# A change to a kernel

A Trainium2 kernel in Tile. Each change is traced through the code before it is run; then its result is given, and at the end why.

## The inputs

From the reference program:

~~~python
D_MODEL = 1024
BATCH = 1
SEQ = 512
DEPTH = 2
GRID_W = 64
CTX_LEN = 256
NORM_EPS = 1e-6
N_MOD = 6
POOL_WINDOWS = (2, 4, 8, 16)
POOL_GROUP = 64
POOL_WIDTH = POOL_GROUP * len(POOL_WINDOWS)
N_HEADS = 8
N_KV_HEADS = 2
HEAD_DIM = 64
Q_PER_KV = N_HEADS // N_KV_HEADS
ATTN_WIDTH = N_HEADS * HEAD_DIM
KV_WIDTH = N_KV_HEADS * HEAD_DIM
Q_BLOCK = 128
ROPE_THETA = 10000.0
HG_HEADS = 4
HG_DK = 64
HG_DV = 64
HG_WIDTH = HG_HEADS * HG_DK
HG_CHUNK = 16
D_FF = ((8 * D_MODEL + 3 * 256 - 1) // (3 * 256)) * 256
IN_SIZES = (POOL_WIDTH,
            ATTN_WIDTH, KV_WIDTH, KV_WIDTH,
            HG_WIDTH, HG_WIDTH,
            HG_WIDTH, HG_WIDTH,
            HG_WIDTH,
            D_MODEL, D_MODEL, D_MODEL)
IN_WIDTH = sum(IN_SIZES)
IN_SPLITS = tuple(int(s) for s in np.cumsum(IN_SIZES)[:-1])
kernel_name = "hybrid_pool_gqa_hgrn2_dit_trunk"
_drawn_inputs = setup_inputs
def setup_inputs(seed: int = 0) -> dict:
    key = jax.random.key(seed)
    ks = jax.random.split(key, 24)
    f32 = jnp.float32
    nrm = lambda k, shape, s: jax.random.normal(k, shape, f32) * s
    return {
        'x': nrm(ks[0], (BATCH, SEQ, D_MODEL), 1.0),
        'c': nrm(ks[1], (BATCH, D_MODEL), 1.0),
        'ctx': nrm(ks[2], (BATCH, CTX_LEN, D_MODEL), 1.0),
        'c_ctx': nrm(ks[3], (D_MODEL,), 1.0),
        'w_ada': nrm(ks[4], (DEPTH, D_MODEL, N_MOD * D_MODEL), 0.5 * D_MODEL ** -0.5),
        'b_ada': nrm(ks[5], (DEPTH, N_MOD * D_MODEL), 0.01),
        'norm1_w': 1.0 + nrm(ks[6], (DEPTH, D_MODEL), 0.02),
        'w_in': nrm(ks[7], (DEPTH, D_MODEL, IN_WIDTH), D_MODEL ** -0.5),
        'pool_w': nrm(ks[8], (DEPTH, len(POOL_WINDOWS), POOL_GROUP, POOL_GROUP), POOL_GROUP ** -0.5),
        'pool_scale': 1.0 + nrm(ks[9], (DEPTH, POOL_WIDTH), 0.1),
        'q_norm_w': 1.0 + nrm(ks[10], (DEPTH, HEAD_DIM), 0.02),
        'k_norm_w': 1.0 + nrm(ks[11], (DEPTH, HEAD_DIM), 0.02),
        'hg_lb_logits': nrm(ks[12], (DEPTH, 2, HG_WIDTH), 0.5),
        'hg_norm_w': 1.0 + nrm(ks[13], (DEPTH, HG_DV), 0.02),
        'w_branch_pool': nrm(ks[14], (DEPTH, POOL_WIDTH, D_MODEL), POOL_WIDTH ** -0.5),
        'w_branch_attn': nrm(ks[15], (DEPTH, ATTN_WIDTH, D_MODEL), ATTN_WIDTH ** -0.5),
        'w_branch_hg': nrm(ks[16], (DEPTH, HG_WIDTH, D_MODEL), HG_WIDTH ** -0.5),
        'w_out': nrm(ks[17], (DEPTH, D_MODEL, D_MODEL), D_MODEL ** -0.5),
        'norm2_w': 1.0 + nrm(ks[18], (DEPTH, D_MODEL), 0.02),
        'w_ffn_in': nrm(ks[19], (DEPTH, D_MODEL, 2 * D_FF), D_MODEL ** -0.5),
        'w_ffn_out': nrm(ks[20], (DEPTH, D_FF, D_MODEL), D_FF ** -0.5),
    }
def setup_inputs(seed=0):
    import zlib
    import numpy as np
    out = dict(_drawn_inputs(seed))
    spreads = {}
    factors = {'ctx': 5.298,
     'b_ada': 3.652,
     'norm1_w': 6.532,
     'pool_scale': 2.673,
     'q_norm_w': 8.0,
     'k_norm_w': 8.0,
     'hg_norm_w': 8.0,
     'norm2_w': 6.79}
    for name, (base, spread) in spreads.items():
        noise = np.random.default_rng([zlib.crc32(name.encode()), seed]).standard_normal(out[name].shape)
        drawn = base * np.exp(spread * noise) if base else spread * noise
        out[name] = jnp.asarray(drawn.astype(out[name].dtype))
    for name, factor in factors.items():
        out[name] = (out[name] * factor).astype(out[name].dtype)
    return out
~~~

## The kernel

This version passes the check below. Parts that the changes do not touch are left out, as marked.

~~~python
from contextlib import ExitStack
import concourse.bass as bass
import concourse.tile as tile
from concourse import mybir
from concourse._compat import with_exitstack
F32 = mybir.dt.float32
F32R = mybir.dt.float32r
I32 = mybir.dt.int32
U8 = mybir.dt.uint8
AF = mybir.ActivationFunctionType
ALU = mybir.AluOpType
AX = mybir.AxisListType
PSUM = bass.MemoryType.PSUM
P = 128
SEQ = 512
CTX = 256
TOK = SEQ + CTX
D = 1024
KD = D // P
DEPTH = 2
NH = 8
NKV = 2
HD = 64
D_FF = 2816
NF = D_FF // P
FPARTS = ((0, 8), (8, 7), (15, 7))
EPS = 1e-6
# ... lines 28 to 34 stand in the diff
    ps = a.ap[0][0]
    return bass.AP(
        tensor=a.tensor,
        offset=a.offset + p0 * ps + off,
        ap=[[ps, n]] + [list(x) for x in dims],
    )
@with_exitstack
def trunk_kernel(ctx: ExitStack, tc: tile.TileContext, io):
    nc = tc.nc
    cst = ctx.enter_context(tc.tile_pool(name="cst", bufs=1))
    pg = ctx.enter_context(tc.tile_pool(name="pg", bufs=NG))
    pw = ctx.enter_context(tc.tile_pool(name="pw", bufs=1))
    pt = ctx.enter_context(tc.tile_pool(name="pt", bufs=1))
    ps = ctx.enter_context(tc.tile_pool(name="ps", bufs=1, space=PSUM))
    dr = ctx.enter_context(tc.tile_pool(name="dr", bufs=1, space=bass.MemoryType.DRAM))
# ... lines 50 to 64 stand in the diff
        return t
    xt = []
    for i in range(KD // 2):
        t = gt(f"x0_{i}")
        nc.sync.dma_start(t, io["xT"][:, 2 * i : 2 * i + 2, :])
        xt.append(t)
    cvec = const("cvec", [P, KD, 2])
    b_ada = const("b_ada", [P, DEPTH, 48])
    normw = const("normw", [P, DEPTH, 2, KD])
    ident = const("ident", [P, P])
    lbl = const("lb", [P, DEPTH, 4])
    masks = cst.tile([P, 7, P], U8, name="masks_u8")
    mstage = pg.tile([P, 7, P], F32, tag="G", name="mstage", padded_shape=[P, 12, P])
    nc.gpsimd.dma_start(mstage, io["masks"])
# ... lines 79 to 89 stand in the diff
        x = pt.tile([P, n], F32, tag="rs_x", name="rs_x", bufs=3)
        y = pt.tile([P, n], I32, tag="rs_y", name="rs_y", bufs=3)
        t = pt.tile([P, n], F32, tag="rs_t", name="rs_t", bufs=3)
        nc.vector.tensor_scalar(x, ss, scale, EPS, ALU.mult, ALU.add)
        nc.vector.tensor_scalar(y, x.bitcast(I32), 1, None, ALU.logical_shift_right)
        nc.vector.tensor_scalar(y, y, -1.0, float(0x5F3759DF), ALU.mult, ALU.add)
        yf = y.bitcast(F32)
        for _ in range(3):
            nc.vector.scalar_tensor_tensor(t, yf, -0.5, yf, ALU.mult, ALU.mult)
# ... lines 99 to 144 stand in the diff
        sc = 8 if n == 0 else 32
        nc.vector.scalar_tensor_tensor(
            amul[l][:, n, 0:nvec, :],
            ada[l][:, 0:nvec, sc : sc + 8],
            1.0,
            normw[:, l, n, :].unsqueeze(1).to_broadcast([P, nvec, KD]),
            ALU.add,
            ALU.mult,
        )
    def xsl(x, d, a, b):
        return x[d // 2][:, d % 2, a:b]
    def norm(l, n, x, groups, h):
        for gi, (a, b) in enumerate(groups):
            w = b - a
            nt = w // P
            acc = t2("nacc", w)
            for d in range(KD):
                sq = acc if d == 0 else t2("nsq", w)
                nc.scalar.activation(sq, xsl(x, d, a, b), AF.Square)
                if d:
                    nc.vector.tensor_tensor(acc, acc, sq, ALU.add)
            tp = pm("nrm_t")
            for j in range(nt):
                nc.tensor.transpose(tp[:, j * P : (j + 1) * P], acc[:, j * P : (j + 1) * P], ident)
            ss = pt.tile([P, nt], F32, tag="nss", name="nss", bufs=2)
            nc.vector.tensor_reduce(ss, tp[:, :w].rearrange("p (j k) -> p j k", k=P), AX.X, ALU.add)
            r = rsqrt(ss, nt, 1.0 / D)
            rb = pm("nrm_b")
            for j in range(nt):
                nc.tensor.matmul(
                    rb[:, j * P : (j + 1) * P],
                    r[:, j : j + 1].to_broadcast([P, P]),
                    ident,
# ... lines 178 to 184 stand in the diff
                nc.vector.tensor_tensor(t, xsl(x, d, a, b), rb[:, :w], ALU.mult)
                nc.scalar.activation(
                    t,
                    t,
                    AF.Identity,
                    bias=ada[l][:, v, sh + d : sh + d + 1],
                    scale=amul[l][:, n, v, d : d + 1],
                )
                split(h[d][:, 0, a:b], h[d][:, 1, a:b], t)
    def split(hi, lo, src):
        nc.scalar.copy(hi, src)
        nc.vector.tensor_tensor(lo, src, hi.bitcast(F32), ALU.subtract)
    def load_w(src, kc, ncol=P):
        pad = [P, 1024 // ncol, ncol]
        hp = pad[1] // 2
        hi = pw.tile([P, kc, ncol], F32R, tag="wh", name="wh", bufs=3, padded_shape=pad)
        lo = pw.tile([P, kc, ncol], F32R, tag="wl", name="wl", bufs=3, padded_shape=pad)
        for k in range(0, kc, hp):
            n = min(hp, kc - k)
            raw = pw.tile([P, n, ncol], F32, tag="wr", name="wr", bufs=3, padded_shape=[P, hp, ncol])
# ... lines 205 to 227 stand in the diff
        return [(t[:, 0], t[:, 1]) for t in tiles]
    lbs = cst.tile([P, 2, 4], F32, name="lbs")
    def lower_bounds():
        m = pt.tile([P, 4], F32, tag="lbm", name="lbm")
        e = pt.tile([P, 2, 4], F32, tag="lbe", name="lbe")
        s = pt.tile([P, 4], F32, tag="lbsum", name="lbsum")
        nc.vector.tensor_tensor(m, lbl[:, 0], lbl[:, 1], ALU.max)
        nc.vector.tensor_tensor(e, lbl, m.unsqueeze(1).to_broadcast([P, 2, 4]), ALU.subtract)
        nc.scalar.activation(e, e, AF.Exp)
        nc.vector.tensor_tensor(s, e[:, 0], e[:, 1], ALU.add)
# ... lines 238 to 256 stand in the diff
                nc.sync.dma_start(xs[:, 2 * i : 2 * i + 2, :], x[i][:, :, :SEQ])
        def cm(i):
            return load_w(io["w_cm"][l, i], KD)
        hv = gt("hv", [P, 6, 256])
        vhl = gt("vhl", [P, 6, NKV, P], F32R)
        kab = [gt(f"kab{i}", [P, 2, TOK], F32R) for i in range(NKV)]
        def hg_proj(j):
            qd = gt("qd")
# ... lines 265 to 296 stand in the diff
                    km = t3("km")
                    nc.scalar.copy(
                        km[:, :qtok].rearrange("p (b q i) -> p b q i", q=2, i=m),
                        view(k2, 0, P, 0, [[2 * m, qtok // (2 * m)], [TOK + m, 2], [1, m]]),
                    )
                for c0, cn in chunk_sets:
                    o = pm("lv")
                    for c in range(c0, c0 + cn):
                        for hh in range(2):
                            r = slice(64 * hh, 64 * hh + 64)
                            tok = slice(c * P, (c + 1) * P)
                            if lev:
                                lhs = km[r, tok]
# ... lines 310 to 312 left out
                            else:
                                lhs = qd[r, 1, tok]
# ... lines 315 to 317 left out
                    src = o.rearrange("p (h c t) -> p h c t", h=2, c=4)[:, :, :cn]
                    dst = at[:, :, c0 : c0 + cn]
                    if lev:
                        mk = masks[:, lev - 1].unsqueeze(1).unsqueeze(1).to_broadcast([P, 2, cn, P])
                        nc.vector.copy_predicated(dst, mk, src)
                    else:
                        nc.scalar.copy(dst, src)
                if not lev:
                    continue
# ... lines 327 to 355 stand in the diff
            us = {}
            for c0, cn in ((4, 2), (0, 4)):
                o = pm("ktp")
                for a in range(2):
                    for c in range(c0, c0 + cn):
                        oo = (a * 4 + c - c0) * P
                        nc.tensor.transpose(o[:, oo : oo + P], k2[:, a, c * P : (c + 1) * P], ident)
                nc.scalar.copy(
# ... lines 364 to 377 left out
                for a, order in ((0, (4, 5, 0, 1, 2, 3)), (1, (5, 4, 3, 2, 1, 0))):
                    for i in range(5):
# ... lines 380 to 383 left out
                        for hh in range(2):
                            r = slice(64 * hh, 64 * hh + 64)
                            src = u_[r, oo + 64 * hh : oo + 64 * hh + 64]
                            dst = st[r, a, cnext, r]
                            if i == 0:
                                nc.vector.tensor_copy(dst, src)
# ... lines 390 to 396 stand in the diff
                w = cn * P
                o = po("hgo")
                for c in range(c0, c0 + cn):
                    oo = slice((c - c0) * P, (c - c0 + 1) * P)
# ... lines 401 to 412 left out
                    for hh in range(2):
                        nc.tensor.matmul(
                            o[64 * hh : 64 * hh + 64, oo],
                            hv[:, c, j * P + 64 * hh : j * P + 64 * hh + 64],
                            at[:, hh, c],
                            start=False,
                            stop=True,
# ... lines 420 to 426 stand in the diff
                    )
                sq = t2("hsq", 512)
                nc.scalar.activation(sq[:, :w], tp[:, :w], AF.Square)
                ss = pt.tile([P, 8], F32, tag="hss", name="hss", bufs=2)
                nc.vector.tensor_reduce(
                    ss[:, : 2 * cn], sq[:, :w].rearrange("p (c k) -> p c k", k=HD), AX.X, ALU.add
                )
                r = rsqrt(ss[:, : 2 * cn], 2 * cn, 1.0 / HD)
                on = t2("on", 512)
                nc.vector.tensor_tensor(
                    on[:, :w].rearrange("p (c k) -> p c k", k=HD),
                    tp[:, :w].rearrange("p (c k) -> p c k", k=HD),
# ... lines 439 to 456 stand in the diff
                )
                split(hgo[j][:, 0, s : s + w], hgo[j][:, 1, s : s + w], sg[:, s : s + w])
        def tm_weights(i):
            out = []
            for kp in range(2):
                hl = load_w(io["w_tm"][l, i, kp], 4, 256)
                out += [(hl[0][:, k], hl[1][:, k]) for k in range(4)]
            return out
        def tm(wts, t):
            o = pd("tm")
            for k in range(KD):
                for jj in range(3):
                    lhs = h[k][:, 1 if jj == 1 else 0, t * P : (t + 1) * P]
                    nc.tensor.matmul(
                        o[:, :256],
                        lhs,
                        wts[k][1 if jj == 2 else 0],
                        start=(k == 0 and jj == 0),
                        stop=(k == KD - 1 and jj == 2),
                    )
            return o
# ... lines 478 to 496 stand in the diff
            s = sq.rearrange("p (h a f i) -> p h a f i", h=nh, a=2, f=2)
            v5 = v.rearrange("p h (a f i) -> p h a f i", a=2, f=2)
            for f in range(2):
                sn = rsin[:, t].rearrange("p (a f i) -> p a f i", a=2, f=2)[:, :, f]
                nc.vector.tensor_tensor(
                    s[:, :, :, f], v5[:, :, :, 1 - f], sn.unsqueeze(1).to_broadcast([P, nh, 2, 16]), ALU.mult
                )
            nc.vector.tensor_tensor(v, v, rcos[:, t].unsqueeze(1).to_broadcast([P, nh, HD]), ALU.mult)
            nc.vector.tensor_tensor(v, v, sq.rearrange("p (h k) -> p h k", k=HD), ALU.add)
            return v
        def tm_hv():
            wts = tm_weights(0)
# ... lines 509 to 511 left out
        def tm_kv():
            wts = tm_weights(1)
            for t in (4, 5, 0, 1, 2, 3):
                o = tm(wts, t)
                vv = o[:, 128:256].rearrange("p (g k) -> p g k", g=NKV)
                nc.scalar.copy(vhl[:, t, :, 0:HD], vv)
                nc.vector.tensor_tensor(
                    vhl[:, t, :, HD:P], vv, vhl[:, t, :, 0:HD].bitcast(F32), ALU.subtract
                )
                kv = qk_norm(o[:, 0:128], NKV, t, 1)
                kh = pt.tile([P, NKV, 2, 2, HD], F32R, tag="kh", name="kh", bufs=2)
# ... lines 523 to 529 stand in the diff
                        nc.tensor.transpose(
                            tp[:, oo : oo + P],
                            kh[:, g, a].rearrange("p d k -> p (d k)").bitcast(F32),
                            ident,
                        )
                for g in range(NKV):
                    nc.scalar.copy(
                        kab[g][:, :, t * P : (t + 1) * P],
                        tp[:, g * 256 : g * 256 + 256].rearrange("p (a t) -> p a t", a=2),
                    )
        def tm_q(hq, qt):
            wts = tm_weights(2 + hq)
            for t in range(nqt):
                o = tm(wts, t)
# ... lines 544 to 550 stand in the diff
                        qh[:, hd].rearrange("p d k -> p (d k)").bitcast(F32),
                        ident,
                    )
                for i in range(2):
                    nc.scalar.copy(
                        qt[2 * hq + i][:, :, t * P : (t + 1) * P],
                        tp[:, i * 256 : (i + 1) * 256].rearrange("p (a t) -> p a t", a=2),
                    )
        def attn_pair(i, qt):
            a32 = t3("a32")
            for hh in range(2):
# ... lines 562 to 565 left out
                for t0, nt, k0, nk in units:
                    nkeys = nk * P
                    pts = [gt("ptp", [P, 2, 3, 256], F32R) for _ in range((nk + 2) // 3)]
                    for t in range(t0, t0 + nt):
                        s = pm("s")
                        lhs = qt[i][:, hh, t * P : (t + 1) * P]
                        for a in range(2):
# ... lines 573 to 576 left out
                            for oo, s0, s1 in rng:
                                nc.tensor.matmul(
                                    s[:, oo : oo + s1 - s0],
                                    lhs,
                                    kab[g][:, a, s0:s1],
                                    start=(a == 0),
                                    stop=(a == 1),
                                )
# ... lines 585 to 607 stand in the diff
                    for kt_ in range(nk):
                        for b in range(2):
                            nc.tensor.matmul(
                                o[:, :w],
                                vhl[:, k0 + kt_, g],
                                pts[kt_ // 3][:, b, kt_ % 3, :w],
                                start=(kt_ == 0 and b == 0),
                                stop=(kt_ == nk - 1 and b == 1),
                            )
                    r = slice(64 * hh, 64 * hh + 64)
                    dst = a32[r, t0 * P : t0 * P + w]
                    nc.scalar.copy(dst, o[64:128, :w])
                    nc.vector.tensor_tensor(dst, o[0:64, :w], dst, ALU.add)
            out = gt(f"ao{i}", dtype=F32R)
            split(out[:, 0, :qtok], out[:, 1, :qtok], a32[:, :qtok])
# ... lines 623 to 628 stand in the diff
                wd = SEQ + 16 if last else TOK + 32
                u, sa, sb = (
                    pg.tile([P, TOK + 32], F32, tag="G", name=n_, padded_shape=[P, 2 * TOK])
# ... lines 632 to 660 left out
                for (s, e), off in segs:
                    ii = slice(off + 8, off + 8 + e - s)
                    nc.vector.tensor_scalar(
# ... lines 664 to 667 left out
                        ALU.mult,
                    )
                    for p_, c_ in ((off + 8, 1), (off + e - s, 9)):
                        nc.vector.tensor_tensor(
                            sb[:, p_ : p_ + 8], sb[:, p_ : p_ + 8], prc[:, j, c_ : c_ + 8], ALU.mult
                        )
# ... lines 674 to 680 stand in the diff
                    )
# ... lines 682 to 725 stand in the diff
        for d in range(KD):
            yt = gt(f"y{d}", dtype=F32R)
            split(yt[:, 0, :qtok], yt[:, 1, :qtok], y32[d // 2][:, d % 2, :qtok])
            y.append(yt)
        x = []
        for i in range(KD // 2):
            t = gt(f"xr_{i}")
            if l == 0:
                nc.sync.dma_start(t, io["xT"][:, 2 * i : 2 * i + 2, :])
            else:
                nc.sync.dma_start(t[:, :, :SEQ], xs[:, 2 * i : 2 * i + 2, :])
            x.append(t)
# ... lines 738 to 778 stand in the diff
    c = {}
    c["ident"] = np.eye(P, dtype=f)
    i = np.arange(P)
    m = np.zeros((P, 7, P), f)
    for lev in range(7):
        b = 1 << lev
        m[:, lev] = (i[:, None] // (2 * b) == i[None] // (2 * b)) & (i[:, None] // b != i[None] // b)
# ... lines 786 to 798 left out
    for gi, w in enumerate(POOL_WINDOWS):
# ... lines 800 to 805 left out
def _layout(inp):
# ... lines 807 to 820 left out
    po, hq, zf, zb, hg, gp = 0, 8, 12, 14, 16, 18
# ... lines 822 to 839 left out
    pw = np.zeros((DEPTH, 2, P, P), np.float32)
    for gi in range(4):
# ... lines 842 to 850 left out
def kernel(**inputs):
# ... lines 852 to 856 left out
    io = {
        k: nc.dram_tensor(k + "_dram", v.shape, mybir.dt.from_np(v.dtype), kind="ExternalInput").ap()
        for k, v in arrays.items()
    }
    io["out"] = nc.dram_tensor("out_dram", (P, KD, SEQ), F32, kind="ExternalOutput").ap()
# ... lines 862 to 866 left out
~~~

## The check

Each version is built for the chip and then run in the instruction-level simulator with its race detector on. The run must end, and the outputs must be finite and agree with the reference within bounds. A version can fail by a data race, a semaphore race, a deadlock, NaN or inf, wrong values, a read of memory that it has not written, or a refusal by the build. The simulator fills memory that was never written with NaN and refuses most reads of bytes that still belong to an earlier tile. Tile gives a tile its slot at its first write; tiles of one tag take their slots in the order in which the code first writes them, while other ready work may be reordered; a deadlock over slots is found when the kernel is built.

## Change 1, to the kernel above

~~~diff
--- before.py
+++ after.py
@@ -28,7 +28,7 @@
 LAT = (0, SEQ)
 CT = (SEQ, TOK)
 N_CM = 34
-NG = 20
+NG = 21
 POOL_WINDOWS = (2, 4, 8, 16)
 def view(t, p0, n, off, dims):
     a = t[:]
@@ -50,15 +50,15 @@
     def gt(name, shape=(P, 2, TOK), dtype=F32):
         return pg.tile(list(shape), dtype, tag="G", name=name)
     def t2(name, n, dtype=F32):
-        return pt.tile([P, n], dtype, tag="t2", name=name, bufs=5, padded_shape=[P, 512])
+        return pt.tile([P, n], dtype, tag="t2", name=name, bufs=4, padded_shape=[P, 512])
     def t3(name):
         return pt.tile([P, TOK], F32, tag="t3", name=name, bufs=4)
     def pd(name):
-        return ps.tile([P, 512], F32, tag="d", name=name, bufs=3)
+        return ps.tile([P, 512], F32, tag="d", name=name, bufs=2)
     def pm(name):
         return ps.tile([P, 1024], F32, tag="m", name=name, bufs=2)
     def po(name):
-        return ps.tile([P, 512], F32, tag="o", name=name, bufs=1)
+        return ps.tile([P, 512], F32, tag="t", name=name, bufs=2)
     def const(name, shape, dtype=F32):
         t = cst.tile(list(shape), dtype, tag=name, name=name)
         nc.gpsimd.dma_start(t, io[name])
@@ -79,11 +79,9 @@
     nc.vector.tensor_copy(masks, mstage)
     rcos = const("rcos", [P, 4, HD])
     rsin = const("rsin", [P, 4, HD])
-    qkn = const("qkn", [P, DEPTH, 2, HD])
     hgn = const("hgn", [P, DEPTH])
     pscale = const("pscale", [P, DEPTH, 2])
     prc = const("prc", [P, 2, 17])
-    poolw = const("poolw", [P, DEPTH, 2, P])
     cs = cst.tile([P, KD, 2], F32, name="cs")
     nc.scalar.activation(cs, cvec, AF.Silu)
     def rsqrt(ss, n, scale):
@@ -99,46 +97,37 @@
             nc.vector.tensor_tensor(t, t, x, ALU.mult)
             nc.vector.scalar_tensor_tensor(yf, t, 1.5, yf, ALU.add, ALU.mult)
         return yf
-    def adaln(l, chunks, nvec):
-        for c in chunks:
-            for g in range(4):
-                cg = 4 * c + g
-                acc = [
-                    pt.tile([P, 256], F32, tag=f"acc{v}", name="acc", bufs=1) for v in range(nvec)
-                ]
-                for kh in range(4):
-                    w = pw.tile([P, 2, 256], F32, tag="wa", name="wa", bufs=2)
-                    nc.sync.dma_start(w, io["w_ada"][l, cg][:, kh * 512 : (kh + 1) * 512])
-                    for k in range(2):
-                        kk = 2 * kh + k
-                        for v in range(nvec):
-                            s = cs[:, kk, v : v + 1]
-                            if kk == 0:
-                                nc.vector.tensor_scalar(acc[v], w[:, k], s, None, ALU.mult)
-                            else:
-                                nc.vector.scalar_tensor_tensor(
-                                    acc[v], w[:, k], s, acc[v], ALU.mult, ALU.add
-                                )
-                tp = po("ada_t")
+    def ada_cg(l, cg, nvec):
+        acc = [pt.tile([P, 256], F32, tag=f"acc{v}", name="acc", bufs=1) for v in range(nvec)]
+        for kh in range(4):
+            w = pw.tile([P, 2, 256], F32, tag="wa", name="wa", bufs=2)
+            nc.sync.dma_start(w, io["w_ada"][l, cg][:, kh * 512 : (kh + 1) * 512])
+            for k in range(2):
+                kk = 2 * kh + k
                 for v in range(nvec):
-                    for j in range(2):
-                        b = 2 * v + j
-                        nc.tensor.transpose(
-                            tp[:, b * P : (b + 1) * P], acc[v][:, j * P : (j + 1) * P], ident
-                        )
-                nc.vector.tensor_reduce(
-                    ada[l][:, 0:nvec, 2 * cg : 2 * cg + 2],
-                    tp[:, : nvec * 256].rearrange("p (v j k) -> p v j k", v=nvec, j=2),
-                    AX.X,
-                    ALU.add,
-                )
-            sl = slice(8 * c, 8 * c + 8)
-            nc.vector.tensor_tensor(
-                ada[l][:, 0:nvec, sl],
-                ada[l][:, 0:nvec, sl],
-                b_ada[:, l, sl].unsqueeze(1).to_broadcast([P, nvec, 8]),
-                ALU.add,
-            )
+                    s = cs[:, kk, v : v + 1]
+                    if kk == 0:
+                        nc.vector.tensor_scalar(acc[v], w[:, k], s, None, ALU.mult)
+                    else:
+                        nc.vector.scalar_tensor_tensor(acc[v], w[:, k], s, acc[v], ALU.mult, ALU.add)
+        tp = po("ada_t")
+        for v in range(nvec):
+            for j in range(2):
+                b = 2 * v + j
+                nc.tensor.transpose(
+                    tp[:, b * P : (b + 1) * P], acc[v][:, j * P : (j + 1) * P], ident
+                )
+        sl = slice(2 * cg, 2 * cg + 2)
+        dst = ada[l][:, 0:nvec, sl]
+        nc.vector.tensor_reduce(
+            dst,
+            tp[:, : nvec * 256].rearrange("p (v j k) -> p v j k", v=nvec, j=2),
+            AX.X,
+            ALU.add,
+        )
+        nc.vector.tensor_tensor(
+            dst, dst, b_ada[:, l, sl].unsqueeze(1).to_broadcast([P, nvec, 2]), ALU.add
+        )
     ada = [cst.tile([P, 2, 48], F32, tag=f"ada{l}", name=f"ada{l}") for l in range(DEPTH)]
     amul = [cst.tile([P, 2, 2, KD], F32, tag=f"amul{l}", name=f"amul{l}") for l in range(DEPTH)]
     def modmul(l, n, nvec):
@@ -178,7 +167,7 @@
                     start=True,
                     stop=True,
                 )
-            v = 0 if a == 0 else 1
+            v = 1 if a >= SEQ else 0
             sh = 0 if n == 0 else 24
             for d in range(KD):
                 t = t2("nt", w)
@@ -205,23 +194,29 @@
             nc.sync.dma_start(raw, src[:, k * ncol : (k + n) * ncol])
             split(hi[:, k : k + n], lo[:, k : k + n], raw)
         return hi, lo
-    def dense(wts, acts, groups, evac, pool=pd):
-        outs = [pool("dn") for _ in groups]
+    def dgroup(wts, acts, grp, evac):
+        s, e = grp
+        o = pd("dn")
         nk = len(wts)
         for i, (w, a) in enumerate(zip(wts, acts)):
             for j in range(3):
-                lhs = w[1] if j == 2 else w[0]
-                x = a[1] if j == 1 else a[0]
-                for o, (s, e) in zip(outs, groups):
-                    nc.tensor.matmul(
-                        o[:, : e - s],
-                        lhs,
-                        x[:, s:e],
-                        start=(i == 0 and j == 0),
-                        stop=(i == nk - 1 and j == 2),
-                    )
-        for o, (s, e) in zip(outs, groups):
-            evac(o[:, : e - s], s, e)
+                nc.tensor.matmul(
+                    o[:, : e - s],
+                    w[1] if j == 2 else w[0],
+                    (a[1] if j == 1 else a[0])[:, s:e],
+                    start=(i == 0 and j == 0),
+                    stop=(i == nk - 1 and j == 2),
+                )
+        evac(o[:, : e - s], s, e)
+    def dense(wts, acts, groups, evac):
+        for g in groups:
+            dgroup(wts, acts, g, evac)
+    def dense_list(jobs):
+        for early in (True, False):
+            for w, acts, groups, ev in jobs:
+                for gi, g in enumerate(groups):
+                    if early == (gi + 1 < len(groups)):
+                        dgroup(w, acts, g, ev)
     def wk(hl, n):
         return [(hl[0][:, k], hl[1][:, k]) for k in range(n)]
     def ak(tiles):
@@ -238,19 +233,50 @@
         nc.vector.reciprocal(s, s)
         nc.vector.tensor_tensor(lbs[:, 0], e[:, 1], s, ALU.mult)
         nc.vector.tensor_tensor(lbs[:, 1], e[:, 0], s, ALU.mult)
-    adaln(0, (1, 0), 2)
+    for c in (1, 0):
+        acc = pm("ada_p")
+        for g in range(4):
+            for kh in range(2):
+                w = pg.tile([P, 4, 256], F32, tag="G", name="wa0", padded_shape=[P, 6, 256])
+                nc.sync.dma_start(w, io["w_ada"][0, 4 * c + g][:, kh * 1024 : (kh + 1) * 1024])
+                for k in range(4):
+                    kk = 4 * kh + k
+                    nc.tensor.matmul(
+                        acc[0:2, g * 256 : (g + 1) * 256],
+                        cs[:, kk, :],
+                        w[:, k],
+                        start=(kk == 0),
+                        stop=(kk == KD - 1),
+                    )
+        tp = po("ada_t")
+        for hf in range(2):
+            row = t2("ada_r", 512)
+            nc.scalar.copy(row[0:2], acc[0:2, hf * 512 : (hf + 1) * 512])
+            for j in range(4):
+                nc.tensor.transpose(
+                    tp[:, (4 * hf + j) * 2 : (4 * hf + j) * 2 + 2], row[0:2, j * P : (j + 1) * P], ident[0:2, 0:2]
+                )
+        sl = slice(8 * c, 8 * c + 8)
+        nc.vector.tensor_tensor(
+            ada[0][:, :, sl],
+            tp[:, 0:16].rearrange("p (j v) -> p v j", v=2),
+            b_ada[:, 0, sl].unsqueeze(1).to_broadcast([P, 2, 8]),
+            ALU.add,
+        )
     modmul(0, 0, 2)
     lower_bounds()
     x = xt
     for l in range(DEPTH):
         last = l == DEPTH - 1
-        qgroups = [LAT] if last else [LAT, CT]
-        agroups = [LAT, CT]
+        qgroups = [LAT] if last else [CT, LAT]
+        agroups = [CT, LAT]
         qtok = SEQ if last else TOK
         nqt = qtok // P
         h = [gt(f"h{l}_{d}", dtype=F32R) for d in range(KD)]
         norm(l, 0, x, agroups, h)
         ha = ak(h)
+        qkn = cst.tile([P, 2, HD], F32, tag="qkn", name="qkn")
+        nc.gpsimd.dma_start(qkn, io["qkn"][:, l])
         if l:
             xs = dr.tile([P, KD, SEQ], F32, name="xs")
             for i in range(KD // 2):
@@ -265,32 +291,30 @@
             q2 = gt("q2")
             k2 = gt("k2")
             f2 = gt("f2")
+            jobs = []
             for dirn in range(2):
-                ai = 1 - dirn
-                ki = dirn
-                lb = lbs[:, 0, 2 * dirn + j : 2 * dirn + j + 1]
-                ol = lbs[:, 1, 2 * dirn + j : 2 * dirn + j + 1]
-                def ev(o, s, e):
-                    f = f2[:, ai, s:e]
-                    k = k2[:, ki, s:e]
+                def ev(o, s, e, dirn=dirn):
+                    lb = lbs[:, 0, 2 * dirn + j : 2 * dirn + j + 1]
+                    ol = lbs[:, 1, 2 * dirn + j : 2 * dirn + j + 1]
+                    f = f2[:, 1 - dirn, s:e]
+                    k = k2[:, dirn, s:e]
                     nc.scalar.activation(f, o, AF.Sigmoid)
                     nc.scalar.activation(k, o, AF.Sigmoid, scale=-1.0)
                     if l:
                         nc.vector.tensor_scalar(f, f, ol, lb, ALU.mult, ALU.add)
                         nc.vector.tensor_scalar(k, k, ol, None, ALU.mult)
-                dense(wk(cm(3 * j + dirn), KD), ha, agroups, ev)
+                jobs.append((wk(cm(3 * j + dirn), KD), ha, agroups, ev))
             def evq(o, s, e):
                 nc.scalar.copy(qd[:, 0, s:e], o)
                 nc.vector.tensor_tensor(q2[:, 0, s:e], f2[:, 0, s:e], qd[:, 0, s:e], ALU.mult)
                 nc.vector.tensor_tensor(q2[:, 1, s:e], f2[:, 1, s:e], qd[:, 0, s:e], ALU.mult)
                 nc.vector.tensor_tensor(qd[:, 1, s:e], k2[:, 0, s:e], k2[:, 1, s:e], ALU.add)
-            dense(wk(cm(3 * j + 2), KD), ha, qgroups, evq)
+            jobs.append((wk(cm(3 * j + 2), KD), ha, qgroups, evq))
+            dense_list(jobs)
             return qd, q2, k2, f2
         chunk_sets = [(0, 4)] if last else [(0, 4), (4, 2)]
         def hg_mix(j, qd, q2, k2, f2):
             at = gt("at", [P, 2, 6, P])
-            pp = f2
-            nb = TOK
             for lev in range(8):
                 m = 1 << (lev - 1) if lev else 0
                 if lev:
@@ -327,29 +351,15 @@
                 nb2 = TOK // (2 * m)
                 nq2 = qtok // (2 * m)
                 oq = view(q2, 0, P, 0, [[2 * m, nq2], [TOK + m, 2], [1, m]])
-                iq = view(pp, 0, P, 1, [[2, nq2], [nb - 1, 2], [0, m]])
+                iq = view(f2, 0, P, m, [[2 * m, nq2], [TOK - m, 2], [0, m]])
                 nc.vector.tensor_tensor(oq, oq, iq, ALU.mult)
-                if m == 1:
-                    for a, pa in ((0, 1), (1, 0)):
-                        ok = view(k2, 0, P, a * TOK + a, [[2, nb2]])
-                        ik = view(f2, 0, P, pa * TOK + pa, [[2, nb2]])
-                        nc.vector.tensor_tensor(ok, ok, ik, ALU.mult)
-                else:
-                    ok = view(k2, 0, P, 0, [[2 * m, nb2], [TOK + m, 2], [1, m]])
-                    ik = view(pp, 0, P, nb + 1, [[2, nb2], [nb - 1, 2], [0, m]])
+                for a, pa in ((0, 1), (1, 0)):
+                    ok = view(k2, 0, P, a * (TOK + m), [[2 * m, nb2], [1, m]])
+                    ik = view(f2, 0, P, pa * TOK + pa * m, [[2 * m, nb2], [0, m]])
                     nc.vector.tensor_tensor(ok, ok, ik, ALU.mult)
-                big = 3 * TOK // (2 if lev % 2 else 4)
-                np_ = pt.tile(
-                    [P, 3 * nb2], F32, tag=f"pp{lev % 2}", name="pp", padded_shape=[P, big]
-                ).rearrange("p (a b) -> p a b", a=3)
-                na = 2 if m == 1 else 3
-                pv = view(pp, 0, P, 0, [[nb, na], [2, nb2]])
-                pv1 = view(pp, 0, P, 1, [[nb, na], [2, nb2]])
-                nc.vector.tensor_tensor(np_[:, :na], pv, pv1, ALU.mult)
-                if m == 1:
-                    nc.scalar.copy(np_[:, 2], np_[:, 0])
-                pp = np_
-                nb = nb2
+                pv = view(f2, 0, P, 0, [[TOK, 2], [2 * m, nb2]])
+                pv1 = view(f2, 0, P, m, [[TOK, 2], [2 * m, nb2]])
+                nc.vector.tensor_tensor(pv, pv, pv1, ALU.mult)
             kt = gt("kt", [P, 2, 6, P])
             st = gt("st", [P, 2, 6, P])
             nc.gpsimd.memset(st, 0.0)
@@ -390,7 +400,7 @@
                             else:
                                 pa = 1 if a == 0 else 0
                                 nc.vector.scalar_tensor_tensor(
-                                    dst, st[r, a, c, r], pp[r, pa, c : c + 1], src, ALU.mult, ALU.add
+                                    dst, st[r, a, c, r], f2[r, pa, c * P : c * P + 1], src, ALU.mult, ALU.add
                                 )
             res = []
             for c0, cn in chunk_sets:
@@ -420,7 +430,7 @@
                         )
                 o32 = t2("o32", 512)
                 nc.scalar.copy(o32[:, :w], o[:, :w])
-                tp = pm("hgt")
+                tp = po("hgt")
                 for c in range(cn):
                     nc.tensor.transpose(
                         tp[:, c * P : (c + 1) * P], o32[:, c * P : (c + 1) * P], ident
@@ -439,18 +449,20 @@
                     r.unsqueeze(2).to_broadcast([P, 2 * cn, HD]),
                     ALU.mult,
                 )
-                tb = pm("hgb")
+                tb = po("hgb")
                 for c in range(cn):
                     nc.tensor.transpose(tb[:, c * P : (c + 1) * P], on[:, c * P : (c + 1) * P], ident)
                 res.append((tb, c0 * P, w))
             return res
         hgo = [gt(f"hgo{j}", dtype=F32R) for j in range(2)]
-        def hg_read(j, res):
+        def hg_gate(j):
             sg = t3("sg")
             dense(
                 wk(cm(6 + j), KD), ha, qgroups,
                 lambda o, s, e: nc.scalar.activation(sg[:, s:e], o, AF.Silu),
             )
+            return sg
+        def hg_read(j, res, sg):
             for tb, s, w in res:
                 nc.vector.scalar_tensor_tensor(
                     sg[:, s : s + w], tb[:, :w], hgn[:, l : l + 1], sg[:, s : s + w], ALU.mult, ALU.mult
@@ -478,19 +490,19 @@
         def qk_norm(o, nh, t, which):
             w = nh * HD
             n = f"qk{which}"
-            sq = t2("qsq", w)
+            sq = pt.tile([P, w], F32, tag="tq", name="qsq", bufs=3, padded_shape=[P, 256])
             nc.scalar.activation(sq, o, AF.Square)
             ss = pt.tile([P, nh], F32, tag=n + "ss", name="qss", bufs=2)
             nc.vector.tensor_reduce(ss, sq.rearrange("p (h k) -> p h k", k=HD), AX.X, ALU.add)
             r = rsqrt(ss, nh, 1.0 / HD)
             if which == 0:
                 nc.vector.tensor_scalar(r, r, HD ** -0.5, None, ALU.mult)
-            v = t2("qv", w).rearrange("p (h k) -> p h k", k=HD)
+            v = pt.tile([P, w], F32, tag="tq", name="qv", bufs=3, padded_shape=[P, 256]).rearrange("p (h k) -> p h k", k=HD)
             nc.vector.tensor_tensor(
                 v, o.rearrange("p (h k) -> p h k", k=HD), r.unsqueeze(2).to_broadcast([P, nh, HD]), ALU.mult
             )
             nc.vector.tensor_tensor(
-                v, v, qkn[:, l, which].unsqueeze(1).to_broadcast([P, nh, HD]), ALU.mult
+                v, v, qkn[:, which].unsqueeze(1).to_broadcast([P, nh, HD]), ALU.mult
             )
             if t >= 4:
                 return v
@@ -523,7 +535,7 @@
                 bc = kv.unsqueeze(2).to_broadcast([P, NKV, 2, HD])
                 nc.scalar.copy(kh[:, :, 0], bc)
                 nc.vector.tensor_tensor(kh[:, :, 1], bc, kh[:, :, 0].bitcast(F32), ALU.subtract)
-                tp = pm("ktr")
+                tp = pd("ktr")
                 for g in range(NKV):
                     for a in range(2):
                         oo = (2 * g + a) * P
@@ -544,7 +556,7 @@
                 q = qk_norm(o[:, :256], NH // 2, t, 0)
                 qh = pt.tile([P, NH // 2, 2, HD], F32R, tag="kh", name="qh", bufs=2)
                 split(qh[:, :, 0], qh[:, :, 1], q)
-                tp = po("qtr")
+                tp = pd("qtr")
                 for hd in range(NH // 2):
                     nc.tensor.transpose(
                         tp[:, hd * P : (hd + 1) * P],
@@ -585,23 +597,27 @@
                         nm = pt.tile([P, 1], F32, tag="nm", name="nm", bufs=4)
                         nc.vector.tensor_reduce(nm, s[:, :nkeys], AX.X, ALU.max, negate=True)
                         e = t3("e")
-                        nc.scalar.activation(e[:, :nkeys], s[:, :nkeys], AF.Exp, bias=nm)
                         den = pt.tile([P, 1], F32, tag="den", name="den", bufs=4)
-                        nc.vector.tensor_reduce(den, e[:, :nkeys], AX.X, ALU.add)
+                        nc.scalar.activation(e[:, :nkeys], s[:, :nkeys], AF.Exp, bias=nm, accum_out=den)
                         nc.vector.reciprocal(den, den)
-                        nc.scalar.activation(e[:, :nkeys], e[:, :nkeys], AF.Copy, scale=den)
-                        tp = pm("ptr")
-                        for kt_ in range(nk):
-                            nc.tensor.transpose(
-                                tp[:, kt_ * P : (kt_ + 1) * P], e[:, kt_ * P : (kt_ + 1) * P], ident
-                            )
+                        if t % 2:
+                            nc.scalar.activation(e[:, :nkeys], e[:, :nkeys], AF.Copy, scale=den)
+                        else:
+                            nc.vector.tensor_scalar(e[:, :nkeys], e[:, :nkeys], den, None, ALU.mult)
                         qs = slice((t - t0) * P, (t - t0 + 1) * P)
                         for b, k1 in enumerate(range(0, nk, 3)):
                             kn = min(3, nk - k1)
+                            tp = po("ptr")
+                            for kt_ in range(kn):
+                                nc.tensor.transpose(
+                                    tp[:, kt_ * P : (kt_ + 1) * P],
+                                    e[:, (k1 + kt_) * P : (k1 + kt_ + 1) * P],
+                                    ident,
+                                )
                             split(
                                 pts[b][:, 0, :kn, qs],
                                 pts[b][:, 1, :kn, qs],
-                                tp[:, k1 * P : (k1 + kn) * P].rearrange("p (k q) -> p k q", q=P),
+                                tp[:, : kn * P].rearrange("p (k q) -> p k q", q=P),
                             )
                     o = po("pv")
                     w = nt * P
@@ -623,6 +639,8 @@
             return out
         def pool_branch():
             outs = []
+            poolw = t2("poolw", 2 * P).rearrange("p (a b) -> p a b", a=2)
+            nc.sync.dma_start(poolw, io["poolw"][:, l])
             for j in range(2):
                 out = gt(f"po{j}", dtype=F32R)
                 segs = [(LAT, 0)] if last else [(LAT, 0), (CT, SEQ + 16)]
@@ -674,7 +692,7 @@
                     nc.vector.tensor_tensor(sb[:, ii], sb[:, ii], u[:, ii], ALU.subtract)
                     o = po("pool")
                     nc.tensor.matmul(
-                        o[:, : e - s], poolw[:, l, j], sb[:, ii], start=True, stop=True
+                        o[:, : e - s], poolw[:, j], sb[:, ii], start=True, stop=True
                     )
                     nc.scalar.activation(
                         sa[:, ii], o[:, : e - s], AF.Copy, scale=pscale[:, l, j : j + 1]
@@ -682,44 +700,53 @@
                     split(out[:, 0, s:e], out[:, 1, s:e], sa[:, ii])
                 outs.append(out)
             return outs
-        pr = [hg_proj(0)]
+        def gate(d, b, raw):
+            sg = pt.tile([P, TOK], F32, tag="gate", name="gate", bufs=3)
+            f = AF.Identity if raw else AF.Sigmoid
+            dense(
+                wk(cm(10 + 3 * d + b), KD), ha, qgroups,
+                lambda o, s, e: nc.scalar.activation(sg[:, s:e], o, f),
+            )
+            return sg
+        pr0 = hg_proj(0)
         tm_hv()
-        r0 = hg_mix(0, *pr[0])
-        hg_read(0, r0)
-        p1 = hg_proj(1)
-        r1 = hg_mix(1, *p1)
-        hg_read(1, r1)
+        mark = tc.cur_priority
         tm_kv()
-        qt = []
-        ao = []
+        pr1 = hg_proj(1)
+        with tc.high_priority(tc.cur_priority - mark + 500):
+            r0 = hg_mix(0, *pr0)
+        mark = tc.cur_priority
+        qt = [gt(f"qt{i}", [P, 2, TOK], F32R) for i in range(4)]
         for hq in range(2):
-            qt += [gt(f"qt{i}", [P, 2, TOK], F32R) for i in range(2)]
             tm_q(hq, qt)
-            ao += [attn_pair(2 * hq + i, qt) for i in range(2)]
+        sgs = [hg_gate(j) for j in range(2)]
+        with tc.high_priority(tc.cur_priority - mark + 500):
+            hg_read(0, r0, sgs[0])
+            r1 = hg_mix(1, *pr1)
+            hg_read(1, r1, sgs[1])
+        ao = [attn_pair(i, qt) for i in range(4)]
+        early = [gate(0, b, True) for b in range(3)]
         pouts = pool_branch()
-        adaln(l, (2, 3, 4, 5), 1 if last else 2)
-        modmul(l, 1, 1 if last else 2)
         bacts = [ak(pouts), ak(ao), ak(hgo)]
         y = []
         y32 = []
         for d in range(KD):
-            gates = []
-            for b in range(3):
-                sg = pt.tile([P, TOK], F32, tag="gate", name="gate", bufs=3)
-                dense(
-                    wk(cm(10 + 3 * d + b), KD), ha, qgroups,
-                    lambda o, s, e: nc.scalar.copy(sg[:, s:e], o),
-                )
-                gates.append(sg)
+            gates = [gate(d, b, False) for b in range(3)] if d else early
             wb = wk(load_w(io["w_br"][l, d], KD), KD)
             for b, (k0, kn) in enumerate(((0, 2), (2, 4), (6, 2))):
                 sg = gates[b]
-                nc.scalar.activation(sg[:, :qtok], sg[:, :qtok], AF.Sigmoid)
+                if d == 0:
+                    nc.scalar.activation(sg[:, :qtok], sg[:, :qtok], AF.Sigmoid)
                 def ev(o, s, e):
                     nc.vector.tensor_tensor(sg[:, s:e], o, sg[:, s:e], ALU.mult)
                 dense(wb[k0 : k0 + kn], bacts[b], qgroups, ev)
             if d % 2 == 0:
                 y32.append(gt("y32"))
+            if l == 0:
+                for cg in range(8 + d * 12 // KD, 8 + (d + 1) * 12 // KD):
+                    ada_cg(0, cg, 2)
+                if d == KD - 1:
+                    modmul(0, 1, 2)
             yd = y32[d // 2][:, d % 2, :qtok]
             nc.vector.tensor_tensor(yd, gates[0][:, :qtok], gates[1][:, :qtok], ALU.add)
             nc.vector.tensor_tensor(yd, yd, gates[2][:, :qtok], ALU.add)
@@ -738,41 +765,74 @@
         ya = ak(y)
         def resid(x, d, gcol):
             def ev(o, s, e):
-                v = 0 if s == 0 else 1
+                v = 1 if s >= SEQ else 0
                 xx = xsl(x, d, s, e)
                 nc.vector.scalar_tensor_tensor(
                     xx, o, ada[l][:, v, gcol + d : gcol + d + 1], xx, ALU.mult, ALU.add
                 )
             return ev
-        for d in range(KD):
-            dense(wk(load_w(io["w_o"][l, d], KD), KD), ya, qgroups, resid(x, d, 16))
+        two = [(0, 256), (256, SEQ)] if last else [CT, LAT]
+        def dense_seq(jobs, split_tail):
+            n = len(jobs) - (3 if split_tail else 0)
+            for ld, acts, ev in jobs[:n]:
+                dense(ld(), acts, qgroups, ev)
+            dense_list([(ld(), acts, two, ev) for ld, acts, ev in jobs[n:]])
+        dense_seq(
+            [
+                (lambda d=d: wk(load_w(io["w_o"][l, d], KD), KD), ya, resid(x, d, 16))
+                for d in range(KD)
+            ],
+            True,
+        )
         h2 = [gt(f"h2{l}_{d}", dtype=F32R) for d in range(KD)]
-        norm(l, 1, x, qgroups, h2)
+        norm(l, 1, x, two, h2)
         h2a = ak(h2)
+        todo = []
         if not last:
-            adaln(l + 1, (1, 0), 2)
-            modmul(l + 1, 0, 2)
+            todo = [(0, cg, 2) for cg in range(20, 24)] + [
+                (1, cg, 2 if cg < 8 else 1) for cg in range(24)
+            ]
         for f0, fn in FPARTS:
             g = []
+            jobs = []
             for i in range(f0, f0 + fn):
                 sa = pt.tile([P, TOK], F32, tag="gate", name="sa", bufs=3)
-                dense(
-                    wk(load_w(io["w_f1"][l, 2 * i], KD), KD), h2a, qgroups,
-                    lambda o, s, e: nc.scalar.activation(sa[:, s:e], o, AF.Silu),
-                )
                 gg = gt("g", dtype=F32R)
-                def ev(o, s, e):
+                def eva(o, s, e, sa=sa):
+                    nc.scalar.activation(sa[:, s:e], o, AF.Silu)
+                def evb(o, s, e, sa=sa, gg=gg):
                     nc.vector.tensor_tensor(sa[:, s:e], o, sa[:, s:e], ALU.mult)
                     split(gg[:, 0, s:e], gg[:, 1, s:e], sa[:, s:e])
-                dense(wk(load_w(io["w_f1"][l, 2 * i + 1], KD), KD), h2a, qgroups, ev)
+                jobs.append((2 * i, eva))
+                jobs.append((2 * i + 1, evb))
                 g.append(gg)
+            ldf = lambda i: wk(load_w(io["w_f1"][l, i], KD), KD)
+            n0 = 3 if f0 == 0 else 0
+            dense_list([(ldf(i), h2a, two, ev) for i, ev in jobs[:n0]])
+            for n, (i, ev) in enumerate(jobs[n0:]):
+                dense(ldf(i), h2a, qgroups, ev)
+                if n % 3 != 2 and todo:
+                    ada_cg(*todo.pop(0))
             ga = ak(g)
-            for d in range(KD):
-                w = wk(load_w(io["w_f2"][l, f0 * KD * P * P + d * fn * P * P :][: fn * P * P].rearrange("(p c) -> p c", p=P), fn), fn)
-                dense(w, ga, qgroups, resid(x, d, 40))
-                if last and f0 + fn == NF:
-                    nc.sync.dma_start(io["out"][:, d], xsl(x, d, 0, SEQ))
-_SHAPES = {}
+            def ldo(d):
+                src = io["w_f2"][l, f0 * KD * P * P + d * fn * P * P :][: fn * P * P]
+                return wk(load_w(src.rearrange("(p c) -> p c", p=P), fn), fn)
+            def evo(d):
+                r = resid(x, d, 40)
+                def ev(o, s, e):
+                    r(o, s, e)
+                    if last and f0 + fn == NF:
+                        nc.sync.dma_start(io["out"][:, d, s:e], xsl(x, d, s, e))
+                return ev
+            dense_seq(
+                [(lambda d=d: ldo(d), ga, evo(d)) for d in range(KD)],
+                f0 + fn == NF and not last,
+            )
+        for t in todo:
+            ada_cg(*t)
+        if not last:
+            modmul(1, 0, 2)
+            modmul(1, 1, 1)
 def _consts():
     import numpy as np
     f = np.float32
~~~

### Trace

1. Hunks in order.
   - NG 20→21. t2 5→4 slots. PSUM "d" 3→2. Tag "o" is replaced by "t" with 2.
   - `qkn` becomes per layer. The `poolw` constant becomes a t2 tile.
   - `adaln` becomes `ada_cg`; layer 0's first chunks go through matmul with G tiles `wa0`.
   - `dense` runs group by group; `dense_list` is new; groups are CT first.
   - `hg_proj` batches three jobs. `hg_mix` updates `f2` in place, and the pp tiles go.
   - `hgt` and `hgb` move from "m" to "t". `hg_gate` is split from `hg_read`.
   - `qk_norm` uses tag "tq". `ktr` and `qtr` use "d"; `ptr` uses "t". The Exp takes `accum_out`.
   - The main order is rearranged under `high_priority`; all four `qt` are created at once.
   - Gates, residual and FFN are regrouped, and `ada_cg` calls are interleaved.

2. Space. PSUM: d 2 banks, m 2×2 banks, t 2 banks, 8 in all, which is what the partition holds. SBUF per partition: G +6144, t2 −2048, poolw −2048, qkn −512, pp (2304+4608) −6912, tq +3072. The net is −2304 bytes, so the build gains room.

3. The adaLN matmul. `acc[0:2, g*256:...]` puts g=0 and 1 in one bank and 2 and 3 in the next. Does g=1's `start` spoil g=0? It clears bits of the bank, not data, as the Trainium skill's PSUM page states, and g=0's eight matmuls precede g=1's on TensorE. g=0 has no later accumulation. Row transposes use K=2 and `ident[0:2, 0:2]`, with 2 output columns for each of 8 indices, 16 columns in all; the rearrange "(j v) -> v j" matches. Closed.

4. In-place `f2`. Level m=1: iq offset 1 step 2, second row at TOK. k reads use TOK+1 and 0. Then `pv` multiplies positions 0,2,4... by 1,3,5.... Level m=2: position 2 holds the product of 2 and 3 from the previous level, as needed. Level m=64: position c*128 ends with the chunk product, and the state step reads `f2[r, pa, c * P : c * P + 1]`. Values agree with the old halving pyramid. `pv` as both output and input has identical addresses. Closed.

5. Weight slots in `dense_list`. `hg_proj` holds three hi/lo pairs until the LAT pass; wh and wl have bufs=3. The FFN start uses `jobs[:3]` and the tail uses three. Each fits. `dirn=dirn`, `sa=sa`, `gg=gg` are bound as defaults, so late calls keep their own tiles. `evq` on CT follows both CT `ev` calls; on LAT likewise.

6. PSUM tag "t" across `hg_mix(0)` and `hg_read(0)`. First chunk set: hgo slot A, hgt B, hgb A after the `o32` copy. Second: hgo B, hgt B after its copy, hgb B after `on`. Both slots are then held by r0. Does anything before `hg_read(0, r0, sgs[0])` want "t"? `tm_q` uses `pd("tm")` and `pd("qtr")`; `hg_gate` uses `pd`. Nothing does, so `hg_read(0)` can drain them. "t3": sg0 and sg1 hold two of four, leaving two for km. Both close.

7. Tag "G", 21 slots. Slots are taken at first write, in the order of the code's writes, so `high_priority` cannot move `hg_mix(1)`'s first writes ahead of `tm_q`'s. Layer 0 after the norm: h 8. `hg_proj(0)` adds f2, k2, qd, q2: 12. `tm_hv` adds hv: 13. `tm_kv` adds vhl and kab 2: 16. `hg_proj(1)` adds 4: 20. `at` of mix 0 is 21.

8. Continuing in mix 0. The printed level-0 branch reads `qd[r, 1, tok]`; later levels use `km`. Taking qd as dead after level 0, 20 remain. `nc.gpsimd.memset(st, 0.0)` takes 21. `kt` comes next, filled from the transposes of k2. If both ktp PSUM tiles can be transposed before `kt` is written, k2 is released and `kt` fits exactly at 21. Lines 364 to 377 are left out, so whether the second transpose set can go first is not shown. Mix 0 is at best exactly full.

9. Mix 1. Mix 0's tiles are gone. In code order `tm_q` writes all of `qt = [gt(...) for i in range(4)]`, then `hg_read(0, ...)` writes hgo0. Held just before mix 1: h 8, hv 1, vhl 1, kab 2, second projection 4, qt 4, hgo0 1, making 21.

10. `at` of mix 1 is first written by the level-0 `nc.scalar.copy(dst, src)`. The matmuls of both chunk sets can run into the two "m" slots first, which releases qd; `at` takes its slot, 21 held. Next comes `st`: k2 may be released after both ktp sets, and `st` then takes that slot, 21 held again.

11. Then `kt`. Holders at best: h 8, hv, vhl, kab 2 (12), qt 4 (16), hgo0 (17), q2 and f2 (19), at (20), st (21). Can any holder finish without `kt`?
   - h is read by later gates through `ha`.
   - hv is read by `hv[:, c, ...]` in the output matmuls.
   - vhl, kab and qt are read by `attn_pair`, whose own G tiles come later in the tag.
   - hgo0 is read through `bacts`.
   - f2 is read in the state update, whose `src` comes from u.
   - at is read in the output matmul, and st by the state update.
   - q2's last reader lies in left-out lines, but its place after the level products points to the inter-chunk output.
   No release is visible, so the 22nd tile has no slot.

12. Correction considered: could q2 be dead after the levels? Then `kt` would fit at 21. But the printed code still multiplies q2 by `iq` at the last level. With m=64 this product follows that level's matmuls, so it has a purpose only if q2 is read afterwards, together with st. The count of 22 stands.

13. Remaining places. Old order: `hg_mix(1)` ran before any qt, vhl or kab was written, so it had slack. Attention: h 8, vhl, kab 2, hgo 2, qt 4 make 17, plus ptp 2 and ao 1, 20. `poolw` in t2 is written by its DMA before the matmul. `resid` tests `s >= SEQ`, correct for the 256 halves. `ada_cg` order: groups 8 to 19 in the d loop, 20 to 23 in `todo`, which is read only by `resid(..., 40)` in d tails after the pops; the first FFN part has 13 remaining jobs with more than four pops before the tail. Closed.

14. Weighing. Arithmetic, PSUM banks and weight slots hold. The one open fault is the G count in the second mix, 22 live tiles against 21, found when the kernel is built. It rests on the code order of first writes and on hidden readers of q2 and writers of kt. The forecast is a slot deadlock at build.

Verdict before the run: it deadlocks (chance of passing: 36 in 100).

### Result

The version deadlocked.

~~~text
DeadlockException: Deadlock detected!
Tile qkn_12872 (needed by I-12873, InstDMACopy from kernel.py::279) is waiting for a slot of tag 'qkn' (without tag= or offset=, a tile's tag is its name) of pool 'cst' (bufs=1); all of that tag's slots are held by qkn_432.
Tile acc_5039 (needed by I-5043, InstTensorScalarPtr from kernel.py::110) is waiting for a slot of tag 'acc0' of pool 'pt' (bufs=1); all of that tag's slots are held by acc_4745.
Tile acc_5040 (needed by I-5044, InstTensorScalarPtr from kernel.py::110) is waiting for a slot of tag 'acc1' of pool 'pt' (bufs=1); all of that tag's slots are held by acc_4746.
Tile wa_5053 (needed by I-5054, InstDMACopy from kernel.py::104) is waiting for a slot of tag 'wa' (without tag= or offset=, a tile's tag is its name) of pool 'pw' (bufs=2); all of that tag's slots are held by wa_5041, wa_5047.
Tile kt_1577 (needed by I-1585, InstTensorCopy from kernel.py::373) is waiting for a slot of tag 'G' of pool 'pg' (bufs=21); all of that tag's slots are held by at_1406, f2_1209, f2_443, h0_0_248, h0_1_249, h0_2_250, h0_3_251, h0_4_252, h0_5_253, h0_6_254, h0_7_255, hv_434, k2_1208, k2_442, kab0_436, kab1_437, q2_1207, q2_441, qd_1206, st_1578, vhl_435.
Tile wh_2114 (needed by I-2118, InstTensorCopy from kernel.py::184) is waiting for a slot of tag 'wh' (without tag= or offset=, a tile's tag is its name) of pool 'pw' (bufs=3); all of that tag's slots are held by wh_1720, wh_1730, wh_2104.
Tile wr_2495 (needed by I-2496, InstDMACopy from kernel.py::194) is waiting for a slot of tag 'wr' (without tag= or offset=, a tile's tag is its name) of pool 'pw' (bufs=3); all of that tag's slots are held by wr_2116, wr_2120, wr_2491.
If the tiles on a line above must be live at the same time, raise bufs= for their tag or give some of them another tag.
  line 922, in kernel: with tile.TileContext(nc) as tc:
~~~

## Trying a fix

The G line of the message stops at `kt_1577` of the first mix. Its 21 holders are h 8, hv, vhl, kab 2, the whole second projection (qd, q2, k2, f2), and the first mix's q2, k2, f2, at and st. Step 8 left this open: `k2_442` is not freed before the first write of `kt`, likely because another "m" tile stands between the two `ktp` sets. The change set it off by placing `hg_proj(1)` before `hg_mix(0)`. The second mix repeats the slip: 8 + 4 + qt 4 + hgo0 + q2, k2, f2 + at, st, kt = 23. With 21 slots, a repair must drop one tile from the first peak and two from the second. Another 6144-byte slot looks too large for SBUF, so reordering is preferred: `hg_proj(1)` after the first mix, the second `tm_q` after the second.

~~~diff
--- before.py
+++ after.py
@@ -713,11 +713,10 @@
         mark = tc.cur_priority
         tm_kv()
-        pr1 = hg_proj(1)
         with tc.high_priority(tc.cur_priority - mark + 500):
             r0 = hg_mix(0, *pr0)
+        pr1 = hg_proj(1)
         mark = tc.cur_priority
         qt = [gt(f"qt{i}", [P, 2, TOK], F32R) for i in range(4)]
-        for hq in range(2):
-            tm_q(hq, qt)
+        tm_q(0, qt)
         sgs = [hg_gate(j) for j in range(2)]
         with tc.high_priority(tc.cur_priority - mark + 500):
@@ -725,4 +724,5 @@
             r1 = hg_mix(1, *pr1)
             hg_read(1, r1, sgs[1])
+        tm_q(1, qt)
         ao = [attn_pair(i, qt) for i in range(4)]
         early = [gate(0, b, True) for b in range(3)]
~~~

The first mix now peaks at 18 G tiles even with its k2 live. The second reaches 8 + 4 + 2 + 1 + 3 + 3 = 21, exactly the slots, again without counting on k2. This needs qd free after level 0, as the first mix's qd was in the message. The added order uses no new tiles, and neither mix waits on the moved calls. A hidden G tile or a later fault remains possible, but a pass is likelier. Chance of passing: 77 in 100.

The patched version passed the check.

The run confirms that the patched order gets past the build and passes the check; it was not run on a chip. It cures the slot fault. The two moves were not tested apart. "neither mix waits on the moved calls" is false: `hg_mix(1, *pr1)` reads what the moved `hg_proj(1)` returns. That another "m" tile stands between the two `ktp` sets is inferred: lines 364 to 377 are left out, and the message shows only that `k2_442` was held. Given up: the place of `hg_proj(1)` ahead of the first mix, and that of the second `tm_q` ahead of the second mix.

## Why change 1 failed

The deciding rule is Tile's slot rule, stated with the check: G tiles take slots in the code's order of first writes, so `high_priority` does not give back slots that earlier code has taken. The earlier kernel was protected by its order: both mixes ran before `tm_kv()`, and mix 0 ran before the second projection.

On a chip. The build stops while the instructions are being ordered, so no program exists and nothing reaches a chip.

The trace in hindsight. Right resource and tag, wrong mix. Steps 7 and 8 reached the true place. Step 8 then left kt to left-out lines, "so whether the second transpose set can go first is not shown"; the message shows `k2_442` still held.

Step 14 is false in "The one open fault is the G count in the second mix": the first mix already overran the tag. Step 10's "k2 may be released after both ktp sets" was a guess, and the held `k2_442` of the first mix speaks against it. Step 11's hidden reader of q2 rested on left-out lines, and the held `q2_441` agrees with it. If k2 stays in mix 1 too, step 11's 22 becomes 23, a count that no run reached. In the patched version, the first mix needs 18 slots and the second 21 by the printed lines, with k2 counted as live in both.

To carry over. When code that writes tiles is moved ahead of a phase that shares their slot tag, count the live tiles at each first write inside every phase that then runs while they are live, the earliest first. Keep a tile counted as held unless the code shows that its last reader can run without the tile that waits.
